# A change to a kernel

A Trainium2 kernel in Tile. Each change is traced through the code before it is run; then its result is given, and at the end why.

## The inputs

From the reference program:

~~~python
D_MODEL = 2048
BATCH = 1
SEQ = 256
DEPTH = 1
EPS = 1e-6
SSD_WIDTH = D_MODEL // 2
SSD_HEAD_DIM = 64
SSD_HEADS = SSD_WIDTH // SSD_HEAD_DIM
SSD_GROUPS = 2
SSD_STATE = 128
SSD_CONV = 4
SSD_CHUNK = 128
ATT_WIDTH = D_MODEL - SSD_WIDTH
ATT_HEAD_DIM = 128
ATT_HEADS = ATT_WIDTH // ATT_HEAD_DIM
ATT_KV_HEADS = 4
IDX_HEADS = 16
IDX_HEAD_DIM = 64
IDX_TOPK_MAX = 256
Q_BLOCK = 128
D_FF = 4 * D_MODEL
MIX_WIDTH = SSD_WIDTH + ATT_WIDTH
DT_COL_SCALE = 0.1
N_Z = SSD_WIDTH
N_BC = SSD_GROUPS * SSD_STATE
CONV_CH = SSD_WIDTH + 2 * N_BC
N_DT = SSD_HEADS
N_Q = ATT_HEADS * ATT_HEAD_DIM
N_KV = ATT_KV_HEADS * ATT_HEAD_DIM
N_QI = IDX_HEADS * IDX_HEAD_DIM
N_KI = IDX_HEAD_DIM
N_WI = IDX_HEADS
IN_SIZES = (N_Z, CONV_CH, N_DT, N_Q, N_KV, N_KV, N_QI, N_KI, N_WI)
IN_WIDTH = N_Z + CONV_CH + N_DT + N_Q + 2 * N_KV + N_QI + N_KI + N_WI
kernel_name = "hymba_ssd_dsa_hybrid"
_drawn_inputs = setup_inputs
def setup_inputs(seed: int = 0) -> dict:
    key = jax.random.key(seed)
    ks = jax.random.split(key, 20)
    f32 = jnp.float32
    nrm = lambda k, shape, s: jax.random.normal(k, shape, f32) * s
    gain = lambda k, shape: 1.0 + 0.02 * jax.random.normal(k, shape, f32)
    x = jax.random.normal(ks[0], (BATCH, SEQ, D_MODEL), f32)
    col_scale = jnp.ones((IN_WIDTH,), f32).at[N_Z + CONV_CH:N_Z + CONV_CH + N_DT].set(DT_COL_SCALE)
    w_in = nrm(ks[1], (DEPTH, D_MODEL, IN_WIDTH), D_MODEL ** -0.5) * col_scale
    conv_w = nrm(ks[2], (DEPTH, SSD_CONV, CONV_CH), SSD_CONV ** -0.5)
    conv_b = nrm(ks[3], (DEPTH, CONV_CH), 0.01)
    u = jax.random.uniform(ks[4], (DEPTH, SSD_HEADS), f32)
    dt0 = jnp.exp(u * (jnp.log(0.1) - jnp.log(0.001)) + jnp.log(0.001))
    dt_bias = dt0 + jnp.log(-jnp.expm1(-dt0))
    a_log = jnp.log(jax.random.uniform(ks[5], (DEPTH, SSD_HEADS), f32, 1.0, 16.0))
    d_skip = 1.0 + 0.1 * jax.random.normal(ks[6], (DEPTH, SSD_HEADS), f32)
    return {
        "x": x,
        "g_mix": gain(ks[7], (DEPTH, D_MODEL)),
        "w_in": w_in,
        "conv_w": conv_w,
        "conv_b": conv_b,
        "dt_bias": dt_bias,
        "a_log": a_log,
        "d_skip": d_skip,
        "g_ssd": gain(ks[8], (DEPTH, SSD_WIDTH)),
        "g_q": gain(ks[9], (DEPTH, ATT_HEAD_DIM)),
        "g_k": gain(ks[10], (DEPTH, ATT_HEAD_DIM)),
        "g_kidx": gain(ks[11], (DEPTH, IDX_HEAD_DIM)),
        "w_out": nrm(ks[12], (DEPTH, MIX_WIDTH, D_MODEL), MIX_WIDTH ** -0.5),
        "g_mlp": gain(ks[13], (DEPTH, D_MODEL)),
        "w_up": nrm(ks[14], (DEPTH, D_MODEL, D_FF), D_MODEL ** -0.5),
        "w_down": nrm(ks[15], (DEPTH, D_FF, D_MODEL), D_FF ** -0.5),
    }
def setup_inputs(seed=0):
    import zlib
    import numpy as np
    out = dict(_drawn_inputs(seed))
    spreads = {}
    factors = {'conv_b': 7.509, 'g_ssd': 4.752, 'g_q': 8.0, 'g_k': 8.0, 'g_kidx': 4.74, 'g_mlp': 3.415}
    for name, (base, spread) in spreads.items():
        noise = np.random.default_rng([zlib.crc32(name.encode()), seed]).standard_normal(out[name].shape)
        drawn = base * np.exp(spread * noise) if base else spread * noise
        out[name] = __import__('jax').numpy.asarray(drawn.astype(out[name].dtype))
    for name, factor in factors.items():
        out[name] = (out[name] * factor).astype(out[name].dtype)
    return out
~~~

## The kernel

This version passes the check below. Parts that the changes do not touch are left out, as marked.

~~~python
from contextlib import ExitStack, nullcontext
import numpy as np
import concourse.bass as bass
import concourse.tile as tile
from concourse import mybir
from concourse._compat import with_exitstack
F32 = mybir.dt.float32
F32R = mybir.dt.float32r
I32 = mybir.dt.int32
AF = mybir.ActivationFunctionType
OP = mybir.AluOpType
AX = mybir.AxisListType
P = 128
D = 2048
T = 256
NB = T // P
KT = D // P
DFF = 8192
EPS = 1e-6
NEG = -3.0e38
TAKEN = -3.4e38
MASKED = -1.0e30
TOPK = 64
HP = 600
WARM = 9
WB = 6
RB = 5
WIDE_R = 3
SPARE = 64
SHIFT = 16
SHIFT_W = 32
RUN = 4
STEP = 16
CUTS = {0: 320, 5: 144, 8: 160, 13: 160, 16: 160}
FIRST_W = 32
PARTS = (0, 11, 22, 32)
STEPS = (("SPSPSSPSSPP", "PSSPSPSSPSP"), ("SPSPSSPSSPP", "PSSPSPSSPSP"), ("SPSSPSPSPP", "PSSPSPSSPP"))
TAGS = (("mid", "acc"), ("acc", "mid"), ("mid", "acc"))
UP = ("acc", "mid", "acc")
RING = 16
LATE_DVE = 0.2
FITS = 0.1
MARGIN = 1.0
A11, A21, A12, A22 = range(4)
S1, S2, S4 = 4, 5, 6
S3 = 1
P1, M6, E, F = range(4)
Z0, XBC0, DT0, Q0, K0, V0, QI0, KI0, WI0, END = (
    0, 1024, 2560, 2576, 3600, 4112, 4624, 5648, 5712, 5728)
M0W = 304
IN_BLOCKS = [
    ("k", [(K0, V0)]),
    ("m0", [(KI0, END), (DT0, Q0), (V0, V0 + 208)]),
    ("qi", [(QI0, KI0)]),
    ("xbc", [(XBC0, DT0)]),
    ("m1", [(V0 + 208, QI0)]),
    ("q0", [(Q0, Q0 + 512)]),
    ("q1", [(Q0 + 512, K0)]),
    ("z0", [(Z0, Z0 + 512)]),
    ("z1", [(Z0 + 512, XBC0)]),
]
PAIRED = ("qi", "xbc")
VC = {}
_at = 0
for _n, _w in (("g_mix", 16), ("conv_w", 48), ("conv_b", 12), ("g_ssd", 8), ("g_mlp", 16), ("g_q", 1), ("g_k", 1), ("g_ki", 1)):
    VC[_n] = _at
    _at += _w
NVC = _at
VR = {}
_at = 0
for _n, _w in (("dt_bias", 16), ("a_log", 16), ("d_skip", 16)):
    VR[_n] = _at
    _at += _w
NVR = _at
@with_exitstack
def hymba_kernel(ctx: ExitStack, tc: tile.TileContext, x_first, xn, xt, w_in, w_out, w_up, w_down, vrow, out):
    nc = tc.nc
    ctx.enter_context(tc.manual_schedule(engines={nc.tensor.engine}))
    keep = ctx.enter_context(tc.tile_pool(name="keep", bufs=1))
    small = ctx.enter_context(tc.tile_pool(name="small", bufs=2))
    ps = ctx.enter_context(tc.tile_pool(name="ps", bufs=4, space=bass.MemoryType.PSUM))
    mid_stack = ExitStack()
    consts = mid_stack.enter_context(tc.tile_pool(name="consts", bufs=1))
    wts = mid_stack.enter_context(tc.tile_pool(name="wts", bufs=1))
    mid = mid_stack.enter_context(tc.tile_pool(name="mid", bufs=1))
    u4 = dict(tag="u4", bufs=6)
    u2 = dict(tag="u2", bufs=6)
    Y = dict(k=20, q=8, cb=11, pv=3, gate0=10, gate1=7, res=3, rr=16, conv=9, sc=2, dec=3, y=3)
    tasks = []
    done = set()
    def advance(t):
        try:
            t[1] = next(t[0])
        except StopIteration:
            tasks.remove(t)
            done.add(t[2])
    def spawn(task, name):
        tasks.append([task, 0, name])
        advance(tasks[-1])
    def step():
        for t in list(tasks):
            if isinstance(t[1], int) and t[1] > 0:
                t[1] -= 1
            elif not isinstance(t[1], str) or t[1] in done:
                advance(t)
    def need(name):
        while name not in done:
            step()
    def vcp(name, i=0):
        return vc[:, VC[name] + i:VC[name] + i + 1]
    def operands(src, n, load=None, shift=0, parts=2):
        pitch = (n + 63) // 64 * 64
        with tc.high_priority(offset=HP):
            raw = wts.tile([P, parts, pitch], F32, name="raw", tag="raw", bufs=RB)
            both = wts.tile([P, 2 * parts * pitch + SPARE], F32R, name="w2", tag="w2", bufs=WB)
            hi, lo = (both[:, shift + i * parts * pitch:shift + (i + 1) * parts * pitch]
                      .rearrange("p (k c) -> p k c", k=parts)[:, :, :n] for i in range(2))
            src = src.rearrange("p (k c) -> p k c", k=parts)
            step = parts if load is None else 1
            for i in range(0, parts, step):
                s = slice(i, i + step)
                nc.sync.dma_start(raw[:, s, :n], src[:, s])
                if load is not None:
                    load()
                nc.scalar.copy(hi[:, s], raw[:, s, :n])
                nc.vector.tensor_tensor(lo[:, s], raw[:, s, :n], hi[:, s].bitcast(F32), op=OP.subtract)
        return hi, lo
    other = []
    def interrupted(kind):
        yes = any(o != kind for o in other)
        other.clear()
        return yes
    def mp(name):
        other.append(name)
        return ps.tile([P, 512], F32, name=name, tag="mid")
    def accumulator(tag="acc"):
        return ps.tile([P, 512], F32, name="acc", tag=tag)
    def walk(a):
        return a.rearrange("p (c k i) -> p k c i", k=STEP // RUN, i=RUN)
    def product(src, n, left, load=None):
        acc = [accumulator(), accumulator()]
        cut = interrupted("product") and n == 512
        for kt in range(KT):
            if kt % 2 == 0:
                hi, lo = operands(src[kt // 2], n, load, SHIFT)
            wh, wl = hi[:, kt % 2], lo[:, kt % 2]
            ah, al = left(kt)
            for b in range(NB):
                s = slice(b * P, (b + 1) * P)
                three(acc[b][:, :n], ah[:, s], al[:, s], wh, wl, kt == 0, kt == KT - 1,
                      320 if cut and kt == b == 0 else None)
            step()
        other.append("product")
        return acc
    def three(out, ah, al, wh, wl, first, last, cut=None):
        go = walk if out.shape[-1] != 256 else (lambda a: a)
        at = [0, cut, out.shape[-1]] if cut else [0, out.shape[-1]]
        for i, j in zip(at, at[1:]):
            nc.tensor.matmul(go(out[:, i:j]), ah, go(wh[:, i:j]), start=first and i == 0, stop=False,
                             skip_group_check=True)
        nc.tensor.matmul(go(out), al, go(wh), start=False, stop=False, skip_group_check=True)
        nc.tensor.matmul(go(out), ah, go(wl), start=False, stop=last, skip_group_check=True)
    def product_t(src, right):
        acc = accumulator().rearrange("p (c t) -> p c t", c=2)
        for i in range(4):
            hi, lo = operands(src[i], 1024, shift=SHIFT, parts=1)
            c = i % 2
            for k in range(8):
                kt = 8 * (i // 2) + k
                x = right(kt)
                s = slice(k * P, (k + 1) * P)
                todo = [(hi, 0, 0, T), (lo, 0, 0, T), (hi, 0, T, T)]
                if interrupted("narrow"):
                    todo[:1] = [(hi, 0, 0, P), (hi, P, P, T - P)]
                for j, (w, at, fr, n) in enumerate(todo):
                    nc.tensor.matmul(acc[:, c, at:at + n], w[:, 0, s], x[:, fr:fr + n], start=(i + k + j == 0),
                                     stop=(i >= 2 and k == 7 and j == len(todo) - 1), skip_group_check=True)
                if k % 4 == 3:
                    step()
        other.append("narrow")
        return acc
    def product_w(src, right):
        acc = [accumulator(), accumulator()]
        n = 8
        for at in range(0, KT, n):
            for c, out in enumerate(acc):
                hi, lo = operands(src[c][:, at * P:(at + n) * P], P, shift=SHIFT_W, parts=n)
                for k in range(n):
                    x = right(at + k)
                    todo = [(hi, 0, 2 * T), (lo, 0, T)]
                    if interrupted("wide"):
                        todo[:1] = [(hi, 0, FIRST_W), (hi, FIRST_W, 2 * T - FIRST_W)]
                    for j, (w, fr, m) in enumerate(todo):
                        nc.tensor.matmul(walk(out[:, fr:fr + m]), w[:, k], walk(x[:, fr:fr + m]),
                                         start=(at + k + j == 0), stop=(at + k == KT - 1 and j == len(todo) - 1),
                                         skip_group_check=True)
                    if k % 4 == 3:
                        step()
        other.append("wide")
        return acc
    ones = consts.tile([P, P], F32, name="ones")
    nc.gpsimd.memset(ones, 1.0)
    warm = small.tile([P, 1], F32, name="warm")
    nc.scalar.activation(warm, ones[:, :1], AF.Exp)
    pt = ps.tile([P, 512], F32, name="ps_w", tag="mid")
    for i in range(WARM):
        nc.tensor.matmul(pt[:, :P], ones, ones, start=True, stop=True)
    xv = keep.tile([P, T + NVC], F32, name="xv")
    vc = xv[:, T:]
    keep.tile([P, 48], F32, name="gap0")
    hx = keep.tile([P, KT, 2 * T], F32R, name="hx")
    keep.tile([P, 16], F32, name="gap1")
    room = keep.tile([P, 4096], F32, name="room", tag="xr")
    x_done = []
    n_done = []
    ss1 = keep.tile([P, NB, 4], F32, name="ss1")
    halves = [slice(0, 256), slice(256, 512)]
    def load_x(kt):
        if kt == 0:
            nc.sync.dma_start(xv, x_first)
            x_done.append(xv)
        elif kt == 1:
            x_done.append(mid.tile([P, 2, T], F32, name="xT", **u4)[:, 0])
            nc.sync.dma_start(x_done[1], xt[:, 1, :])
        else:
            both = mid.tile([P, 2, T], F32, name="xT", **u4)
            nc.sync.dma_start(both, xt[:, kt:kt + 2, :])
            x_done.extend(both[:, i] for i in range(2))
    def cast_x(kt, first):
        xT = x_done[kt][:, :T]
        if kt == 0:
            hi, raw = first
            nc.vector.tensor_scalar(hx[:, kt, :T], xT, vcp("g_mix", kt), None, op0=OP.mult)
            nc.scalar.copy(hi[:, 0, halves[0]], raw[:, 0, halves[0]])
            nc.vector.tensor_copy(hi[:, 0, halves[1]], raw[:, 0, halves[1]])
        else:
            nc.scalar.activation(hx[:, kt, :T], xT, AF.Copy, scale=vcp("g_mix", kt))
        nc.vector.scalar_tensor_tensor(hx[:, kt, T:], xT, vcp("g_mix", kt), hx[:, kt, :T].bitcast(F32),
                                       op0=OP.mult, op1=OP.subtract)
    def load_n(j):
        n_done.append(mid.tile([P, NB, 512], F32, name="xrow", **u4))
        nc.sync.dma_start(n_done[j], xn[:, :, 512 * j:512 * j + 512])
    def square_n(j):
        for b in range(NB):
            nc.scalar.activation(n_done[j][:, b, :], n_done[j][:, b, :], AF.Square, accum_out=ss1[:, b, j:j + 1])
    def h_left(kt):
        return hx[:, kt, :T], hx[:, kt, T:]
# ... lines 248 to 253 left out
    def in_block(name, load=None):
        o, n = in_off[name]
        src = w_in[o:o + n * D].rearrange("(g p c) -> g p c", g=8, p=P)
        return product(src, n, h_left, load)
    def first_blocks():
# ... lines 259 to 261 left out
        for kt in range(KT):
            if kt % 2 == 0:
                with tc.high_priority(offset=HP):
                    tiles = []
                    for src, n in zip(srcs, (512, M0W)):
                        pitch = (n + 63) // 64 * 64
                        raw = wts.tile([P, 2, pitch], F32, name="raw", tag="raw", bufs=RB)
                        both = wts.tile([P, 4 * pitch + SPARE], F32R, name="w2", tag="w2", bufs=WB)
# ... lines 270 to 310 left out
    def in_pair(name, i):
        o = in_off[name][0] + i * 256 * D
        return product_t(w_in[o:o + 256 * D].rearrange("(h p c) -> h p c", h=4, p=P), lambda kt: hx[:, kt, :])
    first_of_all = tc.high_priority()
    first_of_all.__enter__()
    jp = consts.tile([P, P], I32, name="jp")
    nc.gpsimd.iota(jp, pattern=[[1, P]], base=0, channel_multiplier=-1)
    ident = consts.tile([P, P], F32, name="ident")
    nc.vector.tensor_scalar(ident, jp, 0.0, None, op0=OP.is_equal)
    le = consts.tile([P, P], F32, name="le")
    nc.vector.tensor_scalar(le, jp, 0.0, None, op0=OP.is_ge)
    gt = consts.tile([P, P], F32, name="gt")
    nc.vector.tensor_scalar(gt, jp, 0.0, None, op0=OP.is_lt)
    gtr = consts.tile([P, P], F32R, name="gtr")
    nc.vector.tensor_copy(gtr, gt)
    neg = consts.tile([P, T], F32, name="neg")
# ... lines 327 to 329 left out
    def rsqrt(dst, src, scale, name, v=nc.vector):
        shape = list(src.shape)
        h = small.tile(shape, F32, name=f"rx_{name}", tag="rx")
        v.tensor_scalar(h, src, 0.5 * scale, 0.5 * EPS, op0=OP.mult, op1=OP.add)
        y = small.tile(shape, I32, name=f"ry_{name}", tag="ry")
        v.tensor_scalar(y, h.bitcast(I32), -0.5, float(0x5F3759DF - (1 << 22) - (1 << 31)), op0=OP.mult, op1=OP.add)
        yf = y.bitcast(F32)
        t = small.tile(shape, F32, name=f"rt_{name}", tag="rt")
# ... lines 338 to 342 left out
    rstd = keep.tile([P, NB], F32, name="rstd")
    rrow = mid.tile([P, T], F32, name="rrow")
    vr = keep.tile([P, 48], F32, name="vr")
    def stats():
        nc.sync.dma_start(vr, vrow)
        sst1 = small.tile([P, NB], F32, name="sst1", tag="sst1")
# ... lines 349 to 351 left out
        dg = mid.tile([P, NB, P], F32, name="dg", **u2)
# ... lines 353 to 359 left out
    def evac(dst, src, b):
        nc.scalar.activation(dst, src, AF.Copy, scale=rstd[:, b:b + 1])
# ... lines 362 to 364 left out
    def transposes(src, n, name):
        pt = mp(f"pt_{name}")
        for i in range(n):
            nc.tensor.transpose(pt[:, i * P:(i + 1) * P], src[:, i * P:(i + 1) * P], ident)
        return pt
    def head_norm(acc, dst, gain, name):
        if name[0] != "k":
            yield "rstd"
        s4 = small.tile([P, NB, 4], F32, name="s4", tag="s4")
        r4 = small.tile([P, NB, 4], F32, name="r4", tag="r4")
        src = []
        for b in range(NB):
            t = mid.tile([P, 512], F32, name="qn", **u2)
# ... lines 378 to 382 left out
            sq = mid.tile([P, 512], F32, name="sq", **u2)
# ... lines 384 to 400 left out
    sm = [mid.tile([P, 96], F32, name=f"sm{b}") for b in range(NB)]
    kss = keep.tile([P, NB], F32, name="kss")
    krs = keep.tile([P, NB], F32, name="krs")
    kih = mid.tile([P, T], F32R, name="kih")
    kil = mid.tile([P, 2, T], F32R, name="kil")
    qis = []
    wis = mid.tile([P, NB, 16], F32, name="wis")
    def index_keys():
        for b in range(NB):
            j = small.tile([P, 64], F32, name="kj", tag="kj")
# ... lines 411 to 413 left out
        for b in range(NB):
            kd.append(mid.tile([P, 2, 64], F32, name=f"kd{b}", **u2))
# ... lines 416 to 428 left out
    def index_queries(acc):
        st = mid.tile([P, 4, T], F32R, name="qis", **u4)
        qis.append(st)
        s4 = st.rearrange("p (c r) t -> p c r t", r=2)
        for i in range(2):
            s, o = slice(64 * i, 64 * i + 64), slice(64 - 64 * i, 128 - 64 * i)
            nc.scalar.copy(s4[s, :, i, :], acc[s])
            nc.vector.tensor_tensor(s4[o, :, i, :], acc[s], s4[s, :, i, :].bitcast(F32), op=OP.subtract)
    def row(n, w=16):
        return vr[:, VR[n]:VR[n] + w]
    dt = mid.tile([P, NB, 16], F32, name="dt")
    adt = mid.tile([P, NB, 16], F32, name="adt")
    adh = mid.tile([P, NB, 16], F32R, name="adh")
    adl = mid.tile([P, NB, 16], F32R, name="adl")
    dst_ = mid.tile([P, 16], F32, name="dstate")
    eac = mid.tile([P, 16], F32, name="eac")
    def rates():
        ea = mid.tile([P, 16], F32, name="ea")
        nc.scalar.activation(ea, row("a_log"), AF.Exp)
        e = mid.tile([P, NB, 16], F32, name="sp_e")
        for b in range(NB):
            nc.vector.tensor_tensor(dt[:, b, :], sm[b][:, 80:96], row("dt_bias"), op=OP.add)
        na = mid.tile([P, NB, 16], F32, name="sp_a")
        nc.vector.scalar_tensor_tensor(na, dt, -1.0, dt, op0=OP.mult, op1=OP.max)
        nc.scalar.activation(e, na, AF.Exp, scale=-1.0)
        s = mid.tile([P, NB, 16], F32, name="sp_s")
# ... lines 455 to 457 left out
        u = mid.tile([P, NB, 16], F32, name="sp_u")
        nc.vector.tensor_tensor(u, s, s, op=OP.mult)
        pl = mid.tile([P, NB, 16], F32, name="sp_p")
# ... lines 461 to 476 left out
    amask = mid.tile([P, NB, T], F32, name="amask")
    def choose(b):
        nk = (b + 1) * P
        sc = mid.tile([P, T], F32, name=f"sc{b}", tag="sc", bufs=2)
        first = True
        for g in range(4):
# ... lines 483 to 487 left out
            for r in range(2):
                rl = mid.tile([P, 2, T], F32, name="rl", **u2)
# ... lines 490 to 498 left out
        for it in range(TOPK // 8):
            m8 = small.tile([P, 8], F32, name="m8", tag="m8")
# ... lines 501 to 505 left out
    def index():
        yield "index_keys"
        yield 5
        yield from choose(0)
        yield from choose(1)
    xs = mid.tile([P, NB, 1024], F32, name="xs")
    bc = mid.tile([P, 4, T], F32, name="bc")
    hd = lambda t: t.rearrange("p (h d) -> p h d", d=64)
    def conv(acc, i):
        pad = mid.tile([P, 2, T + 3], F32, name="pad", tag="pad", bufs=2)
        nc.gpsimd.memset(pad[:, :, :3], 0.0)
        nc.vector.tensor_tensor(pad[:, :, 3:], acc, rrow[:, None, :].to_broadcast([P, 2, T]), op=OP.mult)
        o = mid.tile([P, 2, T], F32, name="xc", **u2) if i < 4 else bc[:, 2 * (i - 4):2 * (i - 4) + 2, :]
# ... lines 519 to 536 left out
    bn = mid.tile([P, T], F32, name="bn")
    cbm = mid.tile([P, NB, 2, P], F32, name="cbm")
    def inputs():
        yield "conv3"
        xdd[0] = mid.tile([P, 1024], F32, name="xdd", **u4)
        nc.vector.tensor_tensor(hd(xdd[0]), hd(xdt[:, 0, :]), dst_[:, :, None].to_broadcast([P, 16, 64]), op=OP.mult)
    def states():
# ... lines 544 to 558 left out
        state = mid.tile([P, 1024], F32, name="state", **u4)
# ... lines 560 to 565 left out
    def ssd(c, g):
        m = []
        for q in range(2):
            h0 = 8 * g + 4 * q
            vvs = []
            for a in (adh, adl):
                vvs.append(mid.tile([P, 4, P], F32R, name="vv", tag="vv", bufs=4))
# ... lines 573 to 578 left out
            mt = mid.tile([P, 4, P], F32, name="mt", **u2)
# ... lines 580 to 590 left out
        if c == 1:
            pt = mp("ps_yo")
            nc.tensor.matmul(pt, bc[:, 2 + g, P:], xdd[1][:, 512 * g:512 * g + 512], start=True, stop=True)
            t = mid.tile([P, 512], F32, name="yo", **u2)
# ... lines 595 to 597 left out
    def ssd_all():
        yield "states"
        yield 2
        for g in range(2):
            for c in range(NB):
                yield from ssd(c, g)
            done.add(f"ssd{g}")
    yah = mid.tile([P, 8, T], F32R, name="yah")
    yal = mid.tile([P, 8, T], F32R, name="yal")
    def split(hi, lo, k0, b, pt):
        p3 = pt.rearrange("p (k t) -> p k t", k=4)
        s = slice(b * P, (b + 1) * P)
        nc.scalar.copy(hi[:, k0:k0 + 4, s], p3)
        nc.vector.tensor_tensor(lo[:, k0:k0 + 4, s], p3, hi[:, k0:k0 + 4, s].bitcast(F32), op=OP.subtract)
    def attend(hp, b, qT):
        nk = (b + 1) * P
        L = mid.tile([P, 4, T], F32, name=f"L{b}", **u4)
        mx = small.tile([P, 4], F32, name="mx", tag="mx")
        sm4 = small.tile([P, 4], F32, name="sm4", tag="sm4")
# ... lines 617 to 632 left out
        for kb in range(b + 1):
            t = mid.tile([P, 512], F32, name=f"pT{b}{kb}", **u2)
# ... lines 635 to 647 left out
    def attention(hp, acc):
        q = [mid.tile([P, 4, P], F32, name=f"qT{hp}{b}", tag="qT", bufs=3) for b in range(NB)]
        yield from head_norm(acc, q, vcp("g_q"), f"q{hp}")
        yield "k"
        yield "index"
        yield 2
        for b in (1, 0):
            spawn(attend(hp, b, q[b]), f"att{hp}{b}")
            yield 3
# ... lines 657 to 671 left out
    def gate(g, acc):
        s2 = small.tile([P, NB], F32, name="s2", tag="s2")
        r2 = small.tile([P, NB], F32, name="r2", tag="r2")
        zs = []
        for b in range(NB):
            zs.append(mid.tile([P, 512], F32, name="zs", **u2))
# ... lines 678 to 680 left out
        for b in range(NB):
            nc.vector.tensor_tensor(rows[b], rows[b], zs[b], op=OP.mult)
            j = mid.tile([P, 512], F32, name="zj", **u2)
            nc.scalar.activation(j, rows[b], AF.Square, accum_out=s2[:, b:b + 1])
        rsqrt(r2, s2, 1.0 / 512, f"z{g}", nc.vector)
        hi = mid.tile([P, 4, T], F32R, name="ysh", **u4)
        lo = mid.tile([P, 4, T], F32R, name="ysl", **u4)
# ... lines 688 to 694 left out
    def run():
# ... lines 696 to 733 left out
        xr = keep.tile([P, NB, D], F32, name="xr", tag="xr")
        for j in range(4):
            nc.sync.dma_start(xr[:, :, 512 * j:512 * j + 512], xn[:, :, 512 * j:512 * j + 512])
        def y_left(kt):
            if kt < 8:
                return yah[:, kt, :], yal[:, kt, :]
            need(f"gate{kt // 4 - 2}")
            hi, lo = ys[kt // 4 - 2]
            return hi[:, kt % 4, :], lo[:, kt % 4, :]
        ss2 = keep.tile([P, NB, 4], F32, name="ss2")
        box = []
        def squares(j, rows, junk):
            for b in range(NB):
                nc.scalar.activation(junk[b], rows[b], AF.Square, accum_out=ss2[:, b, j:j + 1])
        def residual(j, acc):
# ... lines 749 to 754 left out
            if not box:
                box.append(keep.tile([P, KT, 2 * T], F32R, name="x2x", tag="hx"))
            yield from split_rows(rows, box[0][:, :, :T], box[0][:, :, T:], 4 * j, lambda kt: vcp("g_mlp", kt),
                                  urgent)
            if j < 3:
                squares(j, rows, [mid.tile([P, 512], F32, name="junk2", **u2) for _ in range(NB)])
# ... lines 761 to 764 left out
    def x2(kt):
        if kt >= KT - 4:
            need("res3")
        return box[0][:, kt, :]
# ... lines 769 to 771 left out
    sst = keep.tile([P, NB], F32, name="sst")
    rs2 = keep.tile([P, NB], F32, name="rs2")
    factors = keep.tile([P, 2 * NB], F32, name="rs4")
    rs4, mean2 = (factors[:, i * NB:(i + 1) * NB] for i in range(2))
    def row_factors(junk):
        squares(3, [xr[:, b, 1536:] for b in range(NB)], junk)
        nc.vector.tensor_reduce(out=sst, in_=ss2, axis=AX.X, op=OP.add)
        rsqrt(rs2, sst, 1.0 / D, "x2")
        nc.vector.tensor_tensor(rs4, rs2, rs2, op=OP.mult)
        nc.vector.tensor_scalar(mean2, sst, 1.0 / D, EPS, op0=OP.mult, op1=OP.add)
    mid_stack.close()
    units = ctx.enter_context(tc.tile_pool(name="units", bufs=1))
    mlp = ctx.enter_context(tc.tile_pool(name="mlp", bufs=1))
    carry = units.tile([P, 8, 512], F32, name="carry")
    ring = mlp.tile([P, 2 * RING * 512 + SPARE], F32R, name="w2m")
    half = [slice(0, 512), slice(512, 1024)]
    order = {}
    for h in range(3):
        own = [[i for i, s in enumerate(STEPS[h][0]) if s == c] for c in "SP"]
        for j in range(2):
            left = [list(o) for o in own]
            order[h, j] = [(left["SP".index(s)].pop(0), s == "S") for s in STEPS[h][j]]
    PE, ACT, DVE, DMA = range(4)
    RATES = {ACT: (0.833e-3, 0.08), DVE: (1.04e-3, 0.075)}
    ops = []
    class Op:
        def __init__(self, engine, size, emit, *after):
            self.engine, self.emit, self.start = engine, emit, None
            self.time = size if engine in (PE, DMA) else RATES[engine][0] * size + RATES[engine][1]
            self.after = [a for a in after + (last.get(engine),) if a]
            if engine in last:
                last[engine] = self
            self.due = 1e9
            self.number = len(ops)
            ops.append(self)
        def seen(self, engine):
            return self.start + self.time + (LATE[self.engine] if engine != self.engine or engine in (ACT, DVE) else 0)
    LATE = {PE: 0.2, ACT: 0.17, DVE: LATE_DVE, DMA: 2.0}
    last = {PE: None, DMA: None}
    urgent = lambda: tc.high_priority(offset=HP)
    banks = {tag: [[[] for _ in range(4)], 0, None] for tag in ("acc", "mid")}
    def bank(tag):
        slots, at, before = banks[tag]
        banks[tag][1] = (at + 1) % 4
        return slots[at], list(slots[at]) + [before]
# ... lines 817 to 820 left out
    def load(src, n):
        box = []
        def emit():
            with urgent():
                box.append(mlp.tile([P, 2048 // n, n], F32, name="rawm", bufs=WIDE_R))
                nc.sync.dma_start(box[0], src.rearrange("p (k c) -> p k c", c=n))
        raws.append([])
        return box, Op(DMA, 2.8, emit, *raws[-1 - WIDE_R])
    def pieces(hi, lo, x, n, *after):
        def first():
            with urgent():
                nc.scalar.copy(hi(), x())
        def second():
            with urgent():
                nc.vector.tensor_tensor(lo(), x(), hi().bitcast(F32), op=OP.subtract)
        a = Op(ACT, n, first, *after)
        d = Op(DVE, n, second, a)
        raws[-1] += [a, d]
        return a, d
    def take(n):
        nonlocal head, wide
        if wide:
            wide, head = False, head + 1
        at = [(head + i) % RING for i in range(n)]
        head = (head + n) % RING
        return at
# ... lines 847 to 852 left out
                runs.append([i, q, 1])
        made = {}
        for i, q, n in runs:
            hi, lo = (ring[:, a:a + 512 * n].rearrange("p (k c) -> p k c", k=n)
                      for a in (SHIFT + 512 * q, SHIFT + 512 * (RING + q)))
            both = pieces(lambda hi=hi: hi, lambda lo=lo: lo, lambda i=i, n=n: x()[:, i:i + n], 512 * n, *after,
                          *[r for k in range(n) for r in reader[q + k]])
            for k in range(n):
                made[q + k] = both
                reader[q + k] = []
        return [((ring[:, SHIFT + 512 * q:SHIFT + 512 * q + 512],
                  ring[:, SHIFT + 512 * (RING + q):SHIFT + 512 * (RING + q) + 512]), q, made[q]) for q in at]
    def up_weights(src):
        nonlocal head, wide
        raw, got = load(src, P)
        q = head if head + 4 <= RING else 0
        wide, head = True, (q + 4) % RING
        hi, lo = (ring[:, at:at + 2048].rearrange("p (k c) -> p k c", c=P)
                  for at in (SHIFT_W + 512 * q, SHIFT_W + 512 * (RING + q)))
        done = pieces(lambda: hi, lambda: lo, lambda: raw[0], 2048, got,
                      *[r for i in range(q, q + 5) for r in reader[i % RING]])
        for i in range(q, q + 4):
            reader[i] = []
        return hi, lo, q, done
    def plain(src):
        raw, got = load(src, 512)
        w22, w11, w21, w12 = split(take(4), lambda: raw[0], got)
        return [[w11, w12], [w21, w22]]
    def seven(src):
        raw, got = load(src, 512)
        own = split(take(3), lambda: raw[0][:, :3], got)
        low = [w[2][1] for w in own]
        def add(out, a, b):
            def emit():
                with urgent():
                    nc.vector.tensor_tensor(out(raw[0]), a(raw[0]), b(raw[0]), op=OP.add)
            return emit
        two = Op(DVE, 1024, add(lambda r: r[:, ::3], lambda r: r[:, :2], lambda r: r[:, 3:].to_broadcast([P, 2, 512])),
                 *low)
        outer = split(take(2), lambda: raw[0][:, ::3], two)
        for i in range(1, 3):
            two = Op(DVE, 512, add(lambda r, i=i: r[:, i], lambda r, i=i: r[:, i], lambda r, i=i: r[:, i - 1]), two)
        inner = split(take(2), lambda: raw[0][:, 1:3], two)
        raws[-1].append(two)
        return own[1], own[2], own[0], outer[1], outer[0], inner[0], inner[1]
    u = {}
    ready = {}
    acc_of = {}
    ps_of = {}
    homes = {}
    kept_p = {}
    factors_done = None
    full = [None]
    r_free = []
    def place(j, i):
        b, c = divmod(i, 2)
        return xr[:, b, 1024 * j + 512 * c:1024 * j + 512 * c + 512]
    def fresh(tag, box):
        slot, after = bank(tag)
        def alloc():
            box.append(accumulator(tag))
        return slot, after, alloc
    def seed_acc(h, j, i):
        tag = TAGS[h][j]
        box = []
        slot, after, alloc = fresh(tag, box)
        key = (h, j)
        acc_of.setdefault(key, []).append([box, slot, None, tag, after, alloc])
        me = acc_of[key][-1]
        if key == (2, 1):
            return
        def emit():
            alloc()
            if h:
                nc.scalar.copy(box[0], place(j, i))
            else:
                nc.scalar.activation(box[0], place(j, i), AF.Copy, scale=mean2[:, i // 2:i // 2 + 1])
        me[2] = Op(ACT, 512, emit, *after, homes.get((j, i)), factors_done)
        banks[tag][2] = me[2]
        slot[:] = [me[2]]
        me[5] = None
    def seed_p(h, j, i):
        tag = TAGS[h][1 - j]
        box = []
        slot, after, alloc = fresh(tag, box)
        ps_of.setdefault((h, j), []).append([box, slot, None, tag, after, alloc])
        me = ps_of[h, j][-1]
        if not h:
            return
        def emit():
            alloc()
            nc.scalar.copy(box[0], carry[:, 4 * j + (P1, F, E, M6)[i]])
        me[2] = Op(ACT, 512, emit, *after, kept_p[j, i])
        banks[tag][2] = me[2]
        slot[:] = [me[2]]
        me[5] = None
    def up_unit(h, g):
        nonlocal factors_done
        tag = "mid" if (h, g) in ((0, 1), (0, 3)) else UP[h]
        marked = STEPS[h][0][g] == "S"
        final = g == len(STEPS[h][0]) - 1
        sums = []
        f = []
        for c in range(2):
            if h + g == 0:
                acc, done = [first[c]], Op(PE, KT * 0.333, lambda: None)
                slot = banks["acc"][0][c]
                banks["acc"][1] = 2
            else:
                hi, lo, q, made = up_weights(w_up[PARTS[h] + g][c])
                acc = []
                slot, after, alloc = fresh(tag, acc)
                for k in range(0, KT, 4):
                    def emit(k=k, acc=acc, alloc=alloc, hi=hi, lo=lo, c=c):
                        if k == 0:
                            if h == 0 and g == 1 and c == 0:
                                other.append("again")
                            alloc()
                        for i in range(k, k + 4):
                            x = x2(i)
                            todo = [(hi, 0, 2 * T), (lo, 0, T)]
                            if interrupted("wide"):
                                todo[:1] = [(hi, 0, FIRST_W), (hi, FIRST_W, 2 * T - FIRST_W)]
                            for n, (a, fr, m) in enumerate(todo):
                                nc.tensor.matmul(walk(acc[0][:, fr:fr + m]), a[:, i], walk(x[:, fr:fr + m]),
                                                 start=(i + n == 0), stop=(i == KT - 1 and n == len(todo) - 1),
                                                 skip_group_check=True)
                            other.append("wide")
                    done = Op(PE, 4 * 0.333, emit, *made, *(after if k == 0 else ()))
                    if k == 0:
                        banks[tag][2] = done
                    reader[q + k // 4] = [done]
            if final and c and h + g:
                for i in range(2):
                    seed_p(h, 0, i)
            def copy(c=c, acc=acc):
                if c == 0:
                    f.append(mlp.tile([P, 7, P], F32, name="r"))
                r = f[0][:, :4].rearrange("p (c b) t -> p c (b t)", c=2)
                nc.scalar.copy(r[:, c], acc[0][:, T:])
            def plus(c=c, acc=acc):
                r = f[0][:, :4].rearrange("p (c b) t -> p c (b t)", c=2)
                nc.vector.tensor_tensor(r[:, c], r[:, c], acc[0][:, :T], op=OP.add)
            a = Op(ACT, T, copy, done, *(r_free if c == 0 else sums))
            sums.append(Op(DVE, T, plus, a))
            slot[:] = [a, sums[-1]]
        if final:
            for i in range(2, 4):
                seed_p(h, 0, i)
        def square():
            r = f[0][:, :4].rearrange("p (c b) t -> p c (b t)", c=2)
            nc.vector.scalar_tensor_tensor(r, r, 0.0, r, op0=OP.max, op1=OP.mult)
        d = Op(DVE, 512, square, *sums)
        if marked:
            for n, out, a, b, op in ((P, S3, A11, A21, OP.subtract), (P, S2, A22, S3, OP.add)):
                d = Op(DVE, n, lambda out=out, a=a, b=b, op=op: nc.vector.tensor_tensor(
                    f[0][:, out], f[0][:, a], f[0][:, b], op=op), d)
            d = Op(DVE, 2 * P, lambda: nc.vector.tensor_tensor(
                f[0][:, S1::2], f[0][:, A11:A22:2], f[0][:, S2, None].to_broadcast([P, 2, P]), op=OP.subtract), d)
        if (h, g) == (0, 3):
            factors_done = Op(DVE, 2500, lambda: row_factors([carry[:, b] for b in range(NB)]))
        n = 7 if marked else 4
        at = STEPS[h][0][:g].count(STEPS[h][0][g])
        at = at if n == 7 else 10 - at
        box = u[h, g] = []
        def high():
            box.append(units.tile([P, n, P], F32R, name="uh", tag=f"uh{at}", bufs=1))
            box.append(units.tile([P, n, P], F32R, name="ul", tag=f"ul{at}", bufs=1))
            nc.scalar.copy(box[0], f[0][:, :n])
        a = Op(ACT, n * P, high, d)
        d = Op(DVE, n * P, lambda: nc.vector.tensor_tensor(box[1], f[0][:, :n], box[0].bitcast(F32), op=OP.subtract), a)
        ready[h, g] = [a, d]
        r_free[:] = [a, d]
    cut = {}
    count = [0]
    def go(out, left, slot, w, first, last=False):
        three(out, left[0][:, slot], left[1][:, slot], *w, first, last, cut.get(count[0]))
        count[0] += 1
    def add(b, j, c, src, store=False):
        c = slice(1024 * j + c.start, 1024 * j + c.stop)
        nc.vector.scalar_tensor_tensor(xr[:, b, c], src, rs4[:, b:b + 1], xr[:, b, c], op0=OP.mult, op1=OP.add)
        if store:
            nc.sync.dma_start(out[b * P:(b + 1) * P, c], xr[:, b, c])
    def product(bank_of, x, slot, w, start, stop, after, begin):
        box, where, set_, tag, free, alloc = bank_of
        def emit():
            if begin:
                cut.clear()
                if interrupted("down"):
                    cut.update(CUTS)
                count[0] = 0
            if bank_of[5]:
                bank_of[5]()
                bank_of[5] = None
            go(box[0], x, slot, w[0], start, stop)
            if stop:
                other.append("down")
        new = alloc and not bank_of[2]
        me = Op(PE, 0.66, emit, *w[2], *after, bank_of[2], *(free if new else ()))
        if new:
            banks[tag][2] = me
        bank_of[2] = me
        return me
    def down_half(h, j):
        steps = order[h, j]
        end = (h, j) == (2, 1)
        marks = [t for t, s in enumerate(steps) if s[1]]
        opened = set() if end else set(range(4))
        kept = []
        done = []
        for t, (g, marked) in enumerate(steps):
            src = w_down[j, PARTS[h] + g]
            w = seven(src) if marked else plain(src)
            x = u[h, g]
            after = ready[h, g]
            final = t == len(steps) - 1
            if marked:
                b11, b21, b22, t1, t3, t2, t4 = w
                new = t == marks[0] and not h
                acc, ps7 = acc_of[h, j], ps_of[h, j]
                for n, (to, slot, right) in enumerate(((acc[0], A12, b21), (acc[1], S4, b22), (acc[2], A22, t4),
                                                       (ps7[0], A11, b11), (ps7[1], S1, t1), (ps7[2], S3, t3),
                                                       (ps7[3], S2, t2))):
                    p = product(to, x, slot, right, new if n > 2 else n not in opened, t == marks[-1] and n > 2, after,
                                t == 0 and n == 0)
                    opened.add(n)
                    reader[right[1]] = [p]
                    if t == marks[-1] and n > 2:
                        i = n - 3
                        k = Op(ACT, 512, lambda i=i, to=to: nc.scalar.copy(carry[:, 4 * j + (P1, F, E, M6)[i]], to[0][0]), p,
                               to[2])
                        kept_p[j, i] = k
                        to[1][:] = [k]
                        done.append(k)
                if t == marks[-1] and j == 0:
                    for i in range(4):
                        seed_acc(h, 1, i)
                if t == marks[-1] and h == 2:
                    m = carry[:, 4 * j:4 * j + 4]
                    for size, out, a, b, op in (
                            (512, m[:, M6], m[:, P1], m[:, M6], OP.subtract), (512, m[:, E], m[:, M6], m[:, E], OP.add),
                            (1024, m[:, M6::2], m[:, F, None].to_broadcast([P, 2, 512]), m[:, M6:F], OP.subtract)):
                        done = [Op(DVE, size, lambda out=out, a=a, b=b, op=op: nc.vector.tensor_tensor(out, a, b, op=op),
                                   *done)]
            elif end and t >= len(steps) - 2:
                kept.append((x, w, after))
            else:
                acc = acc_of[h, j]
                turn = [(2 * b + c, k) for k in range(2) for c in range(2) for b in range(NB)]
                for n, (i, k) in enumerate(sorted(turn) if final else turn):
                    b, c = divmod(i, 2)
                    p = product(acc[i], x, 2 * k + b, w[k][c], i not in opened, final and k == 1, after, t == 0 and n == 0)
                    opened.add(i)
                    if b:
                        reader[w[k][c][1]] = [p]
                    if final and k:
                        def save(i=i):
                            if h + j == 2:
                                nc.scalar.activation(place(j, i), acc[i][0][0], AF.Copy, scale=rs4[:, i // 2:i // 2 + 1])
                            else:
                                nc.scalar.copy(place(j, i), acc[i][0][0])
                        homes[j, i] = Op(ACT, 512, save, p)
                        acc[i][1][:] = [homes[j, i]]
                if final and j == 0:
                    for i in range(4):
                        seed_p(h, 1, i)
        if h < 2:
            return
        for b, i in ((0, P1), (1, E)):
            done.append(Op(DVE, 1024, lambda b=b, i=i: add(b, j, slice(0, 1024), carry[:, 4 * j + i:4 * j + i + 2]
                                                           .rearrange("p k c -> p (k c)"), not j),
                           *done, *[homes[j, 2 * b + c] for c in range(2)]))
        if not j:
            return
        def rest(to, i, c, n, tail):
            b = i // 2
            size = c.stop - c.start
            def emit():
                first = n
                for left, w, _ in kept:
                    for k in range(2):
                        go(to() if size == 512 else to()[:, c], left, 2 * k + b, [x[:, c] for x in w[k][i % 2][0]], first,
                           tail and left is kept[-1][0] and k == 1)
                        first = False
            return Op(PE, 4 * (0.66 if size == 512 else 0.34), emit, *[o for _, w, a in kept for k in range(2)
                                                                     for o in w[k][i % 2][2] + tuple(a)], acc_of[h, j][i][2])
        acc = acc_of[h, j]
        for i in (0, 2, 1):
            p = rest(lambda i=i: acc[i][0][0], i, slice(0, 512), False, True)
            Op(DVE, 512, lambda i=i: add(i // 2, 1, half[i % 2], acc[i][0][0], True), p, *done)
        c0, c1 = slice(0, 256), slice(256, 512)
        p = rest(lambda: acc[3][0][0], 3, c0, False, True)
        a = Op(DVE, 256, lambda: add(1, 1, slice(512, 768), acc[3][0][0][:, c0], True), p, *done)
        a = Op(DVE, 256, lambda: add(1, 1, slice(768, 1024), acc[3][0][0][:, c1]), p, a)
        more = []
        def last_bank():
            more.append(accumulator(TAGS[2][0]))
            return more[0]
        p = rest(lambda: more[0] if more else last_bank(), 3, c1, True, True)
        Op(DVE, 256, lambda: add(1, 1, slice(768, 1024), more[0][:, c1], True), p, a)
    for h in range(3):
        for g in range(PARTS[h + 1] - PARTS[h]):
            up_unit(h, g)
            if g == 5:
                for i in range(4):
                    seed_acc(h, 0, i)
        for j in range(2):
            down_half(h, j)
    users = [[] for _ in ops]
    for o in ops:
        for a in o.after:
            users[a.number].append(o)
    now = 0.0
    for o in ops:
        if o.engine == PE:
            o.due = now
            now += o.time
    def each():
        waiting = [len(o.after) for o in ops]
        for o in ops:
            if not waiting[o.number]:
                yield o
        pending = [o for o in ops if not waiting[o.number]]
        while pending:
            for n in users[pending.pop().number]:
                waiting[n.number] -= 1
                if not waiting[n.number]:
                    pending.append(n)
                    yield n
    for o in reversed(list(each())):
        if o.engine != PE:
            o.due = min([o.due] + [n.due - o.time - LATE[o.engine] for n in users[o.number]])
    waiting = [len(o.after) for o in ops]
    free = {e: 0.0 if e == PE else -10.0 for e in range(4)}
    able = {e: [o for o in ops if o.engine == e and not o.after] for e in range(4)}
    behind = 0.0
    plan = []
    while any(able.values()):
        best = None
        for e, some in able.items():
            at = {o.number: max([free[e]] + [a.seen(e) for a in o.after]) for o in some}
            if not some:
                continue
            o = min(some, key=lambda o: (o.due, o.number))
            soon = min(some, key=lambda o: (at[o.number], o.due))
            end = at[soon.number] + soon.time
            if end < max(at[o.number] + FITS, o.due + behind - MARGIN):
                if at[soon.number] < at[o.number]:
                    o = soon
            if best is None or at[o.number] < best[0]:
                best = at[o.number], o
        o = best[1]
        o.start = best[0]
        free[o.engine] = o.start + o.time
        if o.engine == PE:
            behind = max(behind, o.start - o.due)
        able[o.engine].remove(o)
        plan.append(o)
        for n in users[o.number]:
            waiting[n.number] -= 1
            if not waiting[n.number]:
                able[n.engine].append(n)
    if len(plan) < len(ops):
        raise Exception("order")
    with tc.manual_schedule(engines={nc.scalar.engine, nc.vector.engine}):
        for o in plan:
            o.emit()
def _tiles(w, n):
    m = w.shape[1] // n
    g = w.shape[0] // 256
    return np.ascontiguousarray(w.reshape(g, 2, P, m, n).transpose(3, 0, 2, 1, 4)).reshape(m, g, P, 2 * n)
def _pairs(w):
    m = w.shape[1] // 256
    return np.ascontiguousarray(w.reshape(2, 8, P, m, 2, P).transpose(3, 0, 4, 2, 1, 5)).reshape(m, 4, P, 1024)
def _columns(w):
    m = w.shape[1] // 256
    return np.ascontiguousarray(w.reshape(KT, P, m, 2, P).transpose(2, 3, 1, 0, 4)).reshape(m, 2, P, KT * P)
def _quarters(w):
    w = w.reshape(32, 2, P, 2, 2, 512)
    w = np.stack([w[:, k, :, :, c] for k, c in ((1, 1), (0, 0), (1, 0), (0, 1))], axis=3)
    return np.ascontiguousarray(w.transpose(2, 0, 1, 3, 4)).reshape(2, 32, P, 4 * 512)
def kernel(x, g_mix, w_in, conv_w, conv_b, dt_bias, a_log, d_skip, g_ssd, g_q, g_k, g_kidx, w_out, g_mlp,
           w_up, w_down):
    import concourse.bacc as bacc
    from concourse.bass_utils import run_bass_kernel_spmd as run
    a = {k: np.asarray(v) for k, v in locals().items() if k in _NAMES}
# ... lines 1239 to 1261 left out
    args = {k: nc.dram_tensor(f"in_{k}", v.shape, F32, kind="ExternalInput").ap() for k, v in arrays.items()}
    out = nc.dram_tensor("out_y", (T, D), F32, kind="ExternalOutput").ap()
# ... lines 1264 to 1267 left out
_NAMES = ("x", "g_mix", "w_in", "conv_w", "conv_b", "dt_bias", "a_log", "d_skip", "g_ssd", "g_q", "g_k", "g_kidx",
          "w_out", "g_mlp", "w_up", "w_down")
~~~

## The check

Each version is built for the chip and then run in the instruction-level simulator with its race detector on. The run must end, and the outputs must be finite and agree with the reference within bounds. A version can fail by a data race, a semaphore race, a deadlock, NaN or inf, wrong values, a read of memory that it has not written, or a refusal by the build. The simulator fills memory that was never written with NaN and refuses most reads of bytes that still belong to an earlier tile. Tile gives a tile its slot at its first write; tiles of one tag take their slots in the order in which the code first writes them, while other ready work may be reordered; a deadlock over slots is found when the kernel is built.

## Change 1, to the kernel above

~~~diff
--- before.py
+++ after.py
@@ -34,13 +34,13 @@
 CUTS = {0: 320, 5: 144, 8: 160, 13: 160, 16: 160}
 FIRST_W = 32
 PARTS = (0, 11, 22, 32)
-STEPS = (("SPSPSSPSSPP", "PSSPSPSSPSP"), ("SPSPSSPSSPP", "PSSPSPSSPSP"), ("SPSSPSPSPP", "PSSPSPSSPP"))
+STEPS = (("SSPSPSPSSPP", "PSSPSPSSPSP"), ("SSPSPSPSSPP", "PSPSSPSPSSP"), ("SPSSPSPSPP", "SSPSPSSPPP"))
 TAGS = (("mid", "acc"), ("acc", "mid"), ("mid", "acc"))
 UP = ("acc", "mid", "acc")
 RING = 16
 LATE_DVE = 0.2
 FITS = 0.1
-MARGIN = 1.0
+MARGIN = 4.0
 A11, A21, A12, A22 = range(4)
 S1, S2, S4 = 4, 5, 6
 S3 = 1
@@ -1010,7 +1010,7 @@
             d = Op(DVE, 2 * P, lambda: nc.vector.tensor_tensor(
                 f[0][:, S1::2], f[0][:, A11:A22:2], f[0][:, S2, None].to_broadcast([P, 2, P]), op=OP.subtract), d)
         if (h, g) == (0, 3):
-            factors_done = Op(DVE, 2500, lambda: row_factors([carry[:, b] for b in range(NB)]))
+            factors_done = Op(DVE, 2500, lambda: row_factors([carry[:, b] for b in range(NB)]), d)
         n = 7 if marked else 4
         at = STEPS[h][0][:g].count(STEPS[h][0][g])
         at = at if n == 7 else 10 - at
~~~

### Trace

1. The diff by hunk.
- `STEPS`: five of six strings; `STEPS[0][1]` stays. It sets which FF group is a seven-product step (S) or a plain one (P), the order in `down_half`, the `uh`/`ul` tags, ring slots and `start` flags on the `acc`/`mid` banks.
- `MARGIN` 1.0 to 4.0: the choice among able ops in the plan.
- `factors_done` gains the predecessor `d`. It touches `carry`, `ss2`, `sst`, `rs2`, `rs4`, `mean2`.

2. Do the counts agree, since `order` pops from `left`? `SSPSPSPSSPP` has S at 0,1,3,5,7,8 and P at 2,4,6,9,10: 6 and 5. `PSSPSPSSPSP` and `PSPSSPSPSSP` have 6 and 5. `SPSSPSPSPP` has 5 and 5, and `SSPSPSSPPP` has S at 0,1,3,5,6 and P at 2,4,7,8,9: 5 and 5. Every pop finds an entry.

3. Do tag sizes fit? S units take `uh0`..`uh5` with 7 slots, P units `10 - at`, that is `uh10`..`uh6` with 4. No tag mixes shapes. A unit of half h+1 writes `uh{at}` after its own PE sums, and `last[PE]` chains those behind every PE reader of half h, so the single buffer is free.

4. Can the ring of 16 overflow with two S steps first? They take 7+7 = 14 slots, and the next P takes 4, wrapping over 2. `split` makes the pieces depend on `reader[q + k]`, and `reader[right[1]] = [p]` was recorded when the earlier step was made. Those PE ops precede the new step's products in the chain, so no cycle forms. The last two P steps of (2,1) hold 8 slots and nothing is taken after them.

5. `MARGIN`: an op enters `able` only at `waiting == 0`, so the plan is still a topological order. `d` is unit (0,3)'s last DVE op; unit (0,3) is now marked, so `d` is the S1/S4 subtraction. It needs no seed of down half 0. `seed_acc(0,0,i)` comes at g == 5 and waits for `factors_done`, so `mean2` precedes its reader. `carry` serves as junk before `kept_p` copies write it, because those follow products that need the seeds.

6. Now the accumulators. For most halves `opened = set() if end else set(range(4))`, and banks are seeded by ACT, so `start` is False by intent. For (2,1), `seed_acc` returns at `if key == (2, 1)`, leaving `me[5] = alloc` and no seed. Each of four banks must get `start=True` from its first product.

7. Do the flags still come out so in (2,1)? Formerly t=0 was P: `i not in opened` was True for i = 0,1,2,3. Now t=0 is S. The loop has n = 0..6:
- n=0,1,2 go to `acc[0..2]`, `n not in opened` is True, start True.
- n=3 goes to `ps7[0]`, start is `new`, False since h=2; that bank was seeded from `carry`.
- after each, `opened.add(n)` runs without regard to the target, so `opened` becomes {0,...,6}, including 3.

8. t=1 is S and touches `acc[0..2]` with start False, correct. t=2 is P: `turn` reaches i=3 with k=0, b=1, c=1. `i not in opened` is False. `bank_of[5]()` takes a fresh tile, then `three` issues all its matmuls with start False. Does anything else open `acc[3]`? t=4, t=7 and `rest` pass False for it; only `more[0]` gets True. Nothing opens it.

9. What lies in that bank? Tag `acc` has four slots. `TAGS[2][1]` is `acc`, and `ps_of[2,0]` used that tag with four tiles just before, so `acc[3]` takes the slot of `ps7[3]`, the M6 running sum. Its bytes were only copied out by ACT. Per the Trainium skill's PSUM page, a matmul without `first_mm` adds where the written bit is set, and engine writes do not clear bits. Full-width matmuls set these bits, so the first product reads and adds the earlier tile's sum.

10. Would the result be harmless otherwise? The DVE ops add `acc[3]` into rows 128:256, columns 1536:2048, scaled by `rs4`. A stale product sum of M6 size would be far beyond bounds.

11. Cuts in (2,1): count 0 opens `acc[0]` over 0:320 with start and 320:512 without. The first clears the whole bank's bits, so the second overwrites.

12. Weighing: the only fault is `opened.add(3)` for a `ps7` product marking `acc[3]` as opened. It holds on every schedule. It first shows as an accumulation onto bytes of the earlier tile, which the simulator should refuse; if accumulation is not counted as such a read, wrong values follow. The forecast is the stale read, with wrong values second.

Verdict before the run: it reads memory that it has not written, or goes out of bounds (chance of passing: 3 in 100).

### Result

The version read memory that it had not written, or went out of bounds.

~~~text
RuntimeError: Attempt to read data for psum tensor acc_8698 (id: 223) accessed memory that's potentially conflicting with
  - acc_8314 (line 137, id: 215)
~~~

## Trying a fix

Step 8 found it: `acc_8698` (id 223) is half (2,1)'s `acc[3]`, first written without `start`; `acc_8314` (id 215) fits step 9's earlier M6 tile. Only `acc` targets may enter `opened`; mending `opened.add(n)` keeps the new `STEPS` and the P branch's test.

~~~diff
--- before.py
+++ after.py
@@ -1076,5 +1076,6 @@
                     p = product(to, x, slot, right, new if n > 2 else n not in opened, t == marks[-1] and n > 2, after,
                                 t == 0 and n == 0)
-                    opened.add(n)
+                    if n < 3:
+                        opened.add(n)
                     reader[right[1]] = [p]
                     if t == marks[-1] and n > 2:
~~~

After the two S steps of (2,1) `opened` holds 0, 1 and 2, so the P step at t=2 opens `acc[3]` with `start` True at its first product and adds later. The other halves start with all four entries, so nothing changes there. No tile, slot or dependency is added. What remains is a later fault in the tail, after the point where the run stopped; `rest` and `more[0]` keep their flags, so passing is likely. Chance of passing: 93 in 100.

The patched version passed the check.

The run confirms that keeping n = 3 out of `opened` removes the refused read and that no later fault appears in the simulator; the patched version was not run on a chip. The patch cures the fault: the first plain step now opens `acc[3]`. It takes back no line of the change. The `STEPS`, `MARGIN` and `d` hunks ran only together, so none is proven alone.

## Why change 1 failed

The rule is the Trainium skill's PSUM page: without `first_mm`, a matmul adds where the bit is set. Earlier full-width matmuls left these bits set, so a chip would add the old sum (not run). In the first kernel `PSSPSPSSPP` began with a plain step, which opened all four banks before any marked step could put 3 into `opened`.

The trace in hindsight. The forecast was right. Steps 7 and 8 decided it, and step 9 named the likely earlier tile.

Step 1 is false in its count: four of the six strings change, and both `STEPS[0][1]` and `STEPS[2][0]` stay. Step 5 is loose: `d` is the last DVE op of unit (0,3) made before `factors_done`, but the unit's own last DVE op is the later subtraction into `box[1]`.

Step 11 is false: "The first clears the whole bank's bits, so the second overwrites", over "0:320" and "320:512". `cut.update(CUTS)` needs `interrupted("down")`. Between the begin of (2,0) and that of (2,1), only "down" is appended to `other`, so `cut` is empty and the opening matmul of `acc[0]` covers 0:512.

Step 10's "far beyond bounds" is a guess about size, not run. The result leaves that open, along with the ring and `MARGIN`; the patched version's pass supports both of these in the simulator.

To carry over. When a reordering changes which kind of step comes first in a PSUM accumulation group, trace the bookkeeping that grants `start` and check that each unseeded bank gets its own opening matmul, especially where one index counts products into different banks.
